# Gated linear attention plus state-space mixer with top-4 mixture of experts

A Trainium2 kernel in raw Bass, and a series of changes to it. Each change is traced through the code, then its result is given.

The kernel normalises 16 meta rows and 256 tokens, projects them through weights held in `ring`, runs a gated linear attention branch and a state-space branch, projects their mix, and then applies 32 experts with the four best chosen per token. Each engine has its own instruction stream inside one block: the sync engine streams weights, the tensor engine does matmuls and transposes into eight named PSUM banks, the scalar and vector engines evacuate and transform the results, and GPSIMD works on data in SBUF. Expert weights come in units, mostly through the eight slots of `ring`, four experts per round, and a dynamic loop handles experts with more than 64 tokens. All order between engines comes from explicit counting semaphores such as `w_landed`, `hT_ps`, `gath_ps` and `xT_dve`. Banks and buffers are reused many times, so a reuse by another engine needs a wait on the engine that used them last.

## The inputs

The reference program's inputs, by name, type and shape:

~~~text
x: float32 [1, 256, 1024]
meta_tokens: float32 [16, 1024]
ln_in_g: float32 [1024]
ln_in_b: float32 [1024]
w_in: float32 [1, 1024, 3096]
gla_w_a2: float32 [1, 16, 256]
gla_b_a: float32 [1, 256]
gla_norm_g: float32 [1, 512]
ssd_conv_w: float32 [1, 4, 1024]
ssd_conv_b: float32 [1, 1024]
ssd_dt_bias: float32 [1, 8]
ssd_a_log: float32 [1, 8]
ssd_d: float32 [1, 8]
ssd_norm_g: float32 [1, 512]
w_out: float32 [1, 1024, 1024]
ln1_g: float32 [1, 1024]
ln1_b: float32 [1, 1024]
router_w: float32 [1, 1024, 32]
router_b: float32 [1, 32]
moe_w_gate: float32 [1, 32, 1024, 1024]
moe_w_up: float32 [1, 32, 1024, 1024]
moe_b_gate: float32 [1, 32, 1024]
moe_b_up: float32 [1, 32, 1024]
moe_w_down: float32 [1, 32, 1024, 1024]
moe_b_down: float32 [1, 32, 1024]
ln2_g: float32 [1, 1024]
ln2_b: float32 [1, 1024]
~~~

## The kernel

This version passes the check below. Parts that the changes do not touch are left out, as marked.

~~~python
import concourse.bass as bass
from concourse import mybir
from contextlib import ExitStack
F32 = mybir.dt.float32
BF16 = mybir.dt.bfloat16
I32 = mybir.dt.int32
U32 = mybir.dt.uint32
ALU = mybir.AluOpType
ACT = mybir.ActivationFunctionType
AX_X = mybir.AxisListType.X
P = 128
D = 1024
KT = D // P
SEQ = 256
NT = SEQ // P
META = 16
TOK = META + SEQ
CHUNK = 64
NCH = SEQ // CHUNK
GKEY, GVAL, GH, GDK, GDV, GRANK = 256, 512, 4, 64, 128, 16
TAU = 16.0
SIN, SHD, SHEADS, SGRP, SST, NCONV = 512, 64, 8, 2, 128, 4
XBC = SIN + 2 * SGRP * SST
XC = XBC // P
NE, FF = 32, 1024
LIMIT, SALPHA = 7.0, 1.702
DN_ALPHA = 2.0 ** 0.25
LN_EPS, RMS_EPS = 1e-5, 1e-6
C_Q, C_K, C_V, C_OG, C_A1, C_Z = 0, 256, 512, 1024, 1536, 1552
C_XBC, C_DT = C_Z + SIN, C_Z + SIN + XBC
MH = (slice(0, META), slice(64, 64 + META))
MH1 = 64 + META
SR = 64 + GRANK + SHEADS
HK, HV = GKEY // 2, GVAL // 2
RING = 8
UW = 4096
HW = UW // 2
RPP = UW // FF
UPE = 3 * D * FF // (P * UW)
UPM = UPE // 3
UNROLL = 4
ROUNDS = NE // UNROLL
SPARE = 3
SL = 64
NJ = SEQ // SL
MAXX = NT * P * 4 // SL
W_ORDER = [C_XBC + 256 * i for i in range(4)] + [C_K, C_V, C_V + 256, C_Q, C_Z, C_Z + 256, C_OG, C_OG + 256]
U_XBC, U_K, U_V, U_Q, U_Z, U_OG, U_OUT = 0, 4, 5, 7, 8, 10, 12
def build(nc, x, meta, ln_in_g, ln_in_b, w_in, gla_w_a2, gla_b_a, gla_norm_g, ssd_conv_w, ssd_conv_b,
          ssd_dt_bias, ssd_a_log, ssd_d, ssd_norm_g, w_out, ln1_g, ln1_b, router_w, router_b,
          w_gate, w_up, b_gate, b_up, w_down, b_down, ln2_g, ln2_b, out):
    with ExitStack() as ctx:
        def sb(name, shape, dt=F32):
            return ctx.enter_context(nc.sbuf_tensor(name, shape, dt))
        def sem(name):
            return ctx.enter_context(nc.semaphore(name))
        ring = sb("ring", [P, RING, UW])
        arena = sb("arena", [P, 19392 + NT * D + HW])
        bank = [ctx.enter_context(nc.psum_tensor(f"bank{i}", [P, 512], F32)) for i in range(8)]
# ... lines 60 to 93 left out
        CT = cut(12736, SGRP, SEQ)
# ... lines 95 to 119 left out
        GT = arena[96:96 + NE, 15296:15296 + SEQ]
# ... lines 121 to 179 left out
        gsum = sm(NT)
        eps = sm(1)
        gq = sm(2, 4)
        bq = sm(2, 4)
        ident = sb("ident", [P, P])
        tri = sb("tri", [P, P])
        residual = tri
        ones = sb("ones", [P, P])
        x_in = [sem(f"x_in{t}") for t in range(NT)]
        meta_in, params_in, small_in, lnin_in, normg_in = sem("meta_in"), sem("params_in"), sem("small_in"), sem("lnin_in"), sem("normg_in")
        ln1_in, ln2_in, bias_in, late_in, out_done = sem("ln1_in"), sem("ln2_in"), sem("bias_in"), sem("late_in"), sem("out_done")
        w_landed = [sem(f"w_landed{n}") for n in range(12)]
        landed = [sem(f"landed{s}") for s in range(RING)]
        spare_in, wout_in = sem("spare_in"), sem("wout_in")
        unit_used = sem("unit_used")
        consts, zeroed, pads = sem("consts"), sem("zeroed"), sem("pads")
        pe_step, dve_step, act_step, pool_step, xstep = sem("pe_step"), sem("dve_step"), sem("act_step"), sem("pool_step"), sem("xstep")
        var_in, rstd_in, nmr_m, nmr_0 = sem("var_in"), sem("rstd_in"), sem("nmr_m"), sem("nmr_0")
        hat_m, hat_0, hat_1 = sem("hat_m"), sem("hat_0"), sem("hat_1")
        pcol_ps, pcol_ok, hT_ps, hT_act, hT_dve, h_ok = sem("pcol_ps"), sem("pcol_ok"), sem("hT_ps"), sem("hT_act"), sem("hT_dve"), sem("h_ok")
        conv_ps, conv, csig_ok, silu, cT_ps, cT_ok = sem("conv_ps"), sem("conv"), sem("csig_ok"), sem("silu"), sem("cT_ps"), sem("cT_ok")
        sT_ps, sT_ok, dtT_ps, dtx_ok, dt_e, dt_ok = sem("sT_ps"), sem("sT_ok"), sem("dtT_ps"), sem("dtx_ok"), sem("dt_e"), sem("dt_ok")
        dsum_ps, dsum_ok, wx_ok, y1_ok = sem("dsum_ps"), sem("dsum_ok"), sem("wx_ok"), sem("y1_ok")
# ... lines 203 to 220 left out
        def linker(eng, s):
            n = [0]
            def link(ins):
                n[0] += 1
                ins.then_inc(s, 1)
                eng.wait_ge(s, n[0])
            return link
        def unit_src(e, u):
            m, q = (w_gate, w_up, w_down)[u // UPM], u % UPM
            rows = slice(q * RPP * P, (q + 1) * RPP * P)
            return m[0, e, rows, :].rearrange("(p k) n -> p (k n)", k=RPP) if isinstance(e, int) else \
                m[0, bass.ds(e, 1), rows, :].rearrange("a (p k) n -> p (a k n)", k=RPP)
        def half_src(e, u, j):
            m, q = (w_gate, w_up, w_down)[u // UPM], u % UPM
            rows = slice(q * RPP * P, (q + 1) * RPP * P)
            return m[0, e, rows, :].rearrange("(p j k) n -> p j (k n)", j=2, k=RPP // 2)[:, j, :]
        def slot(s):
            return ring[:, s, :].rearrange("p (k n) -> p k n", k=RPP)
        def w_unit(n):
            return ring[:, n // 2, (n % 2) * HW:(n % 2 + 1) * HW].rearrange("p (k n) -> p k n", k=KT)
        def unit_dst(v):
            return v.rearrange("p k n -> p (k n)")
        def shuffled(v):
            return v.rearrange("p (q a s k) -> p q a s k", a=2, s=P, k=2)
        def natural(v):
            return v.rearrange("p (q s a k) -> p q a s k", a=2, s=P, k=2)
        def row_group(v, kt):
            return shuffled(v)[:, kt // RPP, kt % RPP // 2, :, kt % 2]
        def ring_at(it, i):
            if isinstance(it, int) and it == ROUNDS - 1:
                return None if i < SPARE else i - SPARE
            return i
        def hT_bank(kt):
            return bank[(4, 5, 6, 7, 0, 1, 2, 3)[kt]][:, 3:3 + TOK]
        block = ctx.enter_context(nc.Block())
        @block.sync
        def _(sp):
            for t in range(NT):
                sp.dma_start(xh[:, t, :], x[0, t * P:(t + 1) * P, :]).then_inc(x_in[t], 16)
            for n, c0 in enumerate(W_ORDER):
                sp.dma_start(w_unit(n), w_in[0, :, c0:c0 + 256].rearrange("(k p) n -> p k n", p=P)).then_inc(w_landed[n], 16)
                if n == 7:
                    sp.dma_start(w_small[:, :, 0:GRANK], w_in[0, :, C_A1:C_A1 + GRANK].rearrange("(k p) n -> p k n", p=P)).then_inc(small_in, 16)
# ... lines 264 to 267 left out
                    sp.dma_start(w_a2e[24:25, :], gla_b_a).then_inc(small_in, 16)
                    sp.dma_start(dtb, ssd_dt_bias.broadcast_to([P, SHEADS])).then_inc(small_in, 16)
                    sp.dma_start(alog, ssd_a_log.broadcast_to([P, SHEADS])).then_inc(small_in, 16)
                    sp.dma_start(dskip, ssd_d.broadcast_to([P, SHEADS])).then_inc(small_in, 16)
            sp.dma_start(lnbc[:, 0, :], ln_in_g.rearrange("(a n) -> a n", a=1).broadcast_to([P, D])).then_inc(lnin_in, 16)
            sp.dma_start(lnbc[:, 1, :], ln_in_b.rearrange("(a n) -> a n", a=1).broadcast_to([P, D])).then_inc(lnin_in, 16)
            sp.dma_start(normg[:, 0:GVAL], gla_norm_g.broadcast_to([P, GVAL])).then_inc(normg_in, 16)
            sp.dma_start(normg[:, GVAL:D], ssd_norm_g.broadcast_to([P, SIN])).then_inc(normg_in, 16)
            for n in range(4):
                sp.dma_start(w_unit(U_OUT + n), w_out[0, :, 256 * n:256 * n + 256].rearrange("(k p) n -> p k n", p=P)).then_inc(wout_in, 16)
            w_used = [((conv_ps, 4),), ((conv_ps, 8),), ((k_ps, 1), (v_ps, 3)), ((q_ps, 1),), ((z_ps, 2),), ((og_ps, 2),),
                      ((wout_ps, 3),), ((wout_ps, 4),)]
            def load_spare(h):
                sp.dma_start(unit_dst(spare[h]), half_src(NE - UNROLL, h // 2, h % 2)).then_inc(spare_in, 16)
            load_spare(0)
            def experts(it):
                first = isinstance(it, int) and it == 0
                for i in range(UPE * UNROLL):
                    at = ring_at(it, i)
# ... lines 287 to 335 left out
        def _(pool):
# ... lines 337 to 344 left out
            nc.gpsimd.memset(tri[CHUNK:P, 0:CHUNK], 0.0).then_inc(consts, 1)
            pool.wait_ge(rstd_in, 1)
            y, v, w = rstd[0:META, 2:3], vtmp[0:META, 2:3], vnew[0:META, 2:3]
            link(nc.gpsimd.tensor_scalar(v, mv[0:META, 2, 1:2], LN_EPS, None, ALU.add))
# ... lines 349 to 352 left out
            link(nc.gpsimd.tensor_tensor(w, mv[0:META, 2, 0:1], y, ALU.mult))
            nc.gpsimd.tensor_scalar(nmr[0:META, 2:3], w, -1.0, None, ALU.mult).then_inc(nmr_m, 1)
            for c in range(XC):
                pool.wait_ge(csig_ok, c + 1)
# ... lines 357 to 394 left out
            by_row = lambda v: v.unsqueeze(2).broadcast_to([P, KT, NE])
            link(nc.gpsimd.tensor_tensor(rwb[:, :].rearrange("p (k e) -> p k e", k=KT), rw[:, :, :], by_row(pcol[:, 64:72]), ALU.mult))
            nc.gpsimd.tensor_tensor(rw[:, :, :], rw[:, :, :], by_row(pcol[:, 56:64]), ALU.mult)
            for n in (4 * NE, 2 * NE, NE):
                ins = nc.gpsimd.tensor_tensor(rwb[:, 0:n], rwb[:, 0:n], rwb[:, n:2 * n], ALU.add)
                if n > NE:
                    link(ins)
            ins.then_inc(rw_ok, 1)
        @block.scalar
        def _(act):
            link = linker(act, act_step)
            act.dma_start(metah[:, :], meta).then_inc(meta_in, 16)
            act.dma_start(prow[0:8, :], ln_in_g.rearrange("(c p) -> c p", p=P)).then_inc(params_in, 16)
            act.dma_start(prow[8:16, :], ln_in_b.rearrange("(c p) -> c p", p=P)).then_inc(params_in, 16)
            act.dma_start(prow[16:48, :], ssd_conv_w[0].rearrange("j (c p) -> (j c) p", p=P)).then_inc(params_in, 16)
            act.dma_start(prow[48:56, :], ssd_conv_b[0].rearrange("(c p) -> c p", p=P)).then_inc(params_in, 16)
            act.dma_start(prow[56:64, :], ln1_g[0].rearrange("(c p) -> c p", p=P)).then_inc(params_in, 16)
            act.dma_start(prow[64:72, :], ln1_b[0].rearrange("(c p) -> c p", p=P)).then_inc(params_in, 16)
            nc.scalar.preload_act_table_set("natural_log_exp_and_others")
            def inv_sqrt(src, dst, wait_for, n, done):
                act.wait_ge(wait_for, n)
                link(nc.scalar.activation(dst, src, ACT.Ln))
                nc.scalar.activation(dst, dst, ACT.Exp, scale=-0.5).then_inc(done, 1)
            def mixT_evac(b, kt):
                nc.scalar.activation(mixT[:, kt:kt + 2, :].rearrange("p a n -> p (a n)"), b[:, :], ACT.Copy).then_inc(mixT_act, 1)
            def inv_std(t, n, m):
                act.wait_ge(var_in, n)
                link(nc.scalar.activation(rstd[0:m, t:t + 1], mv[0:m, t, 1:2], ACT.Ln, bias=eps[0:m, 0:1]))
                nc.scalar.activation(rstd[0:m, t:t + 1], rstd[0:m, t:t + 1], ACT.Exp, scale=-0.5).then_inc(rstd_in, 1)
            inv_std(2, 1, META)
            act.wait_ge(nmr_m, 1)
            nc.scalar.activation(metah[:, :], metah[:, :], ACT.Identity, bias=nmr[0:META, 2:3], scale=rstd[0:META, 2:3]).then_inc(hat_m, 1)
            inv_std(0, 2, P)
            inv_std(1, 3, P)
            act.wait_ge(nmr_0, 1)
            nc.scalar.activation(xh[:, 0, :], xh[:, 0, :], ACT.Identity, bias=nmr[:, 0:1], scale=rstd[:, 0:1]).then_inc(hat_0, 1)
            act.wait_ge(pcol_ok, 1)
            for kt in range(0, KT, 2):
                act.wait_ge(hT_ps, kt + 1)
                nc.scalar.activation(hT[:, kt, :], hT_bank(kt), ACT.Identity, bias=pcol[:, 8 + kt:9 + kt],
                                     scale=pcol[:, kt:kt + 1]).then_inc(hT_act, 1)
            def c_evac(c):
                act.wait_ge(cT_ps, c + 1)
                b = bank[7] if c % 2 == 0 else bank[3]
                dst, at = (xs, c * P) if c < 4 else (Bt, (c - 4) * P)
                nc.scalar.activation(dst[:, 0:NT, at:at + P], b[:, 0:2 * P].rearrange("p (t n) -> p t n", t=NT), ACT.Copy)
                nc.scalar.activation(dst[0:META, 2, at:at + P], b[0:META, 2 * P:3 * P], ACT.Copy).then_inc(cT_ok, 1)
            for c in range(XC):
                act.wait_ge(conv, c + 1)
# ... lines 444 to 449 left out
            nc.scalar.activation(sT[0:24, :], bank[0][0:24, 0:TOK], ACT.Copy)
            nc.scalar.activation(sT[64:SR, :], bank[0][64:SR, 0:TOK], ACT.Copy).then_inc(sT_ok, 1)
            act.wait_ge(dtx_ok, 1)
            act.wait_ge(small_in, 128)
# ... lines 454 to 456 left out
            link(nc.scalar.activation(flat(dt_a), flat(dt_a), ACT.Exp, scale=-1.0))
            nc.scalar.activation(flat(dt_b), flat(dt_a), ACT.Ln, bias=1.0).then_inc(dt_e, 1)
            act.wait_ge(la_ps, 1)
            tmpf = tmp[:, :, :].rearrange("p t n -> p (t n)")
# ... lines 461 to 472 left out
            nc.scalar.activation(dt_w[0:META, 2, :], bank[6][0:META, 16:24], ACT.Exp, scale=TAU)
            nc.scalar.activation(flat(decs), bank[6][:, 32:64], ACT.Exp).then_inc(dsum_ok, 1)
            act.wait_ge(D_ps, 1)
            nc.scalar.activation(tmpf, bank[2][:, :], ACT.Exp)
            for m in MH:
                nc.scalar.activation(expD[m, :], bank[0][m, 0:HK], ACT.Exp)
            nc.scalar.activation(decg, bank[0][:, GKEY:GKEY + 8], ACT.Exp, scale=1.0 / TAU).then_inc(D_ok, 1)
            act.wait_ge(h_ok, NT)
            act.dma_start(lnbc[:, 0, :], ln1_g.broadcast_to([P, D])).then_inc(ln1_in, 16)
            act.dma_start(lnbc[96:96 + NE, 1, :], ln1_b.broadcast_to([NE, D])).then_inc(ln1_in, 16)
            act.dma_start(gq, ln1_g[0].rearrange("(q s k) -> s q k", q=2, k=4)).then_inc(ln1_in, 16)
            act.dma_start(bq, ln1_b[0].rearrange("(q s k) -> s q k", q=2, k=4)).then_inc(ln1_in, 16)
            for t in range(NT):
                act.wait_ge(v_ps, t + 1)
                nc.scalar.activation(v_t[:, t, :], bank[(5, 7)[t]][:, :], ACT.Copy).then_inc(v_ok, 1)
            act.wait_ge(v_ps, 3)
            for m in MH:
                ins = nc.scalar.activation(v_m[m, :], bank[3][m, 0:HV], ACT.Copy)
            ins.then_inc(v_ok, 1)
            act.wait_ge(q_ps, 1)
            nc.scalar.activation(qT[:, :, :].rearrange("p a n -> p (a n)"), bank[5][:, :], ACT.Copy, scale=GDK ** -0.5).then_inc(q_ok, 1)
            for t in range(NT):
                act.wait_ge(z_ps, t + 1)
# ... lines 496 to 528 left out
            def og_sigmoid(t):
                act.wait_ge(og_ps, t + 1)
                nc.scalar.activation(og[:, t, :], bank[(6, 7)[t]][:, :], ACT.Sigmoid).then_inc(og_sig, 1)
# ... lines 532 to 540 left out
            for t in range(NT):
                act.wait_ge(var1, t + 1)
                link(nc.scalar.activation(rstd[:, t:t + 1], mv[:, t, 1:2], ACT.Ln, bias=eps[:, 0:1]))
                nc.scalar.activation(rstd[:, t:t + 1], rstd[:, t:t + 1], ACT.Exp, scale=-0.5).then_inc(rstd1, 1)
                for half in range(2):
                    act.wait_ge(h1T_ps, 2 * t + half + 1)
                    nc.scalar.activation(h1T[:, 4 * half:4 * half + 4, t * P:(t + 1) * P],
                                         bank[((0, 5), (6, 7))[t][half]][:, :].rearrange("p (k n) -> p k n", k=4), ACT.Copy).then_inc(h1T_ok, 1)
                act.wait_ge(rstd_ok, t + 1)
                for q in range(2):
# ... lines 551 to 558 left out
            def xT_evac(g, half, b, dst, done, upto=4):
                act.wait_ge(gath_ps, g + 1)
                if done is not None:
                    act.wait_ge(u_ps, done)
                for k in range(upto):
                    ins = nc.scalar.activation(dst[:, k, :], b[:, k * P:(k + 1) * P], ACT.Identity, bias=bq[:, half, k:k + 1],
                                               scale=gq[:, half, k:k + 1])
                ins.then_inc(xT_ok, 1)
            def tile(n, par, first, second, ahead, tail):
                act.wait_ge(a_ok, n + 1)
                nc.scalar.activation(s_c, a_c, ACT.Sigmoid, scale=SALPHA).then_inc(sig_ok, 1)
                if first:
                    act.wait_ge(GT_ps, 1)
                    nc.scalar.activation(GT, bank[7][96:96 + NE, 0:SEQ], ACT.Copy).then_inc(GT_ok, 1)
                act.wait_ge(selT_ps, n + 1)
                if not (first or second):
                    act.wait_ge(scat[1], n if tail else n - 1)
                nc.scalar.activation(selGT[par], bank[6][:, 0:SEQ], ACT.Copy).then_inc(selGT_ok, 1)
                act.wait_ge(hidT_ps, n + 1)
                if not first:
                    act.wait_ge(d_ps, n)
                nc.scalar.activation(hidT[:, :, :].rearrange("p c n -> p (c n)"), bank[4][:, :], ACT.Copy).then_inc(hidT_ok, 1)
                if ahead is not None:
                    xT_evac(n + 2, par, bank[7], xB if par else xA[ahead], n + 1)
# ... lines 583 to 589 left out
            for k in range(UNROLL):
                tile(NE - UNROLL + k, k % 2, False, False, 1 - k // 2 if k < UNROLL - 2 else None, False)
            act.wait_ge(list_ok, 1)
            nx = act.value_load(xcount[0:1, 0:1], min_val=0, max_val=MAXX)
            with act.If(nx > 0):
                with act.Fori(0, nx) as i:
                    xT_evac(i * 2 + NE, 0, bank[7], xA[0], i + NE)
                    xT_evac(i * 2 + (NE + 1), 1, bank[6], xB, None)
                    tile(i + NE, 0, False, False, None, True)
            inv_sqrt(vtmp[:, 0:NT], rstd[:, 0:NT], var2, 1, rstd2)
            for t in range(NT):
                act.wait_ge(fin, 2 * t + 2)
                act.dma_start(out[0, t * P:(t + 1) * P, 512:D], z2[:, t, 512:D]).then_inc(out_done, 16)
            act.wait_ge(out_done, 16 * 2 * NT)
        @block.tensor
        def _(pe):
            link = linker(pe, pe_step)
            mm = nc.tensor.matmul
            tr = nc.tensor.transpose
            def keep_clock(b, n):
                for _ in range(n):
                    mm(b[:, 0:P], ident[:, :], ident[:, :], start=True, stop=True)
            def wslot(n, kt, a=0, b=256):
                return w_unit(n)[:, kt, a:b]
            pe.wait_ge(consts, 3)
            keep_clock(bank[0], 26)
            pe.wait_ge(params_in, 96)
            tr(bank[3][:, 0:72], prow[:, :], ident[0:72, 0:72]).then_inc(pcol_ps, 1)
            keep_clock(bank[0], 4)
            pe.wait_ge(pads, 1)
            pe.wait_ge(hat_m, 1)
            for kt in range(KT):
                if kt == 7:
                    pe.wait_ge(pcol_ok, 1)
                tr(hT_bank(kt)[:, 0:META], metah[:, kt * P:(kt + 1) * P], ident[0:META, 0:META])
            pe.wait_ge(hat_0, 1)
            for kt in range(KT):
                tr(hT_bank(kt)[:, META:META + P], xh[:, 0, kt * P:(kt + 1) * P], ident[:, :])
            pe.wait_ge(hat_1, 1)
            for kt in range(KT):
                tr(hT_bank(kt)[:, META + P:TOK], xh[:, 1, kt * P:(kt + 1) * P], ident[:, :]).then_inc(hT_ps, 1)
            def c_transposes(c):
                b = bank[7] if c % 2 == 0 else bank[3]
                pe.wait_ge(silu, c + 1)
                if c == 0:
                    pe.wait_ge(pcol_ok, 1)
                if c >= 2:
                    pe.wait_ge(cT_ok, c - 1)
                src = cacc[:, c % 2, :]
                for t in range(NT):
                    tr(b[:, t * P:(t + 1) * P], src[:, META + t * P:META + (t + 1) * P], ident[:, :])
                tr(b[0:META, 2 * P:3 * P], src[:, 0:META], ident[:, :]).then_inc(cT_ps, 1)
            for c in range(XC):
                n = U_XBC + c // 2
                pe.wait_ge(w_landed[n], 16)
                if c >= 3:
                    pe.wait_ge(conv, c - 2)
# ... lines 647 to 659 left out
            def token_major(outs, n):
                for t in range(NT):
                    for kt in range(KT):
                        ins = mm(outs[t], hT[:, kt, META + t * P:META + (t + 1) * P], wslot(n, kt), start=kt == 0, stop=kt == KT - 1)
                return ins
            def meta_rows(dst, cols, slots):
                for kt in range(KT):
                    for m, (n, a) in zip(MH, slots):
                        ins = mm(dst[m, :], hT[:, kt, 0:META], wslot(n, kt, a, a + cols), start=kt == 0, stop=kt == KT - 1)
                return ins
            pe.wait_ge(w_landed[U_K], 16)
            pe.wait_ge(conv, 7)
            token_major([bank[4][:, t * 256:(t + 1) * 256] for t in range(NT)], U_K)
# ... lines 673 to 682 left out
            ins.then_inc(la_ps, 1)
            pe.wait_ge(w_landed[U_V], 16)
            pe.wait_ge(conv, 8)
            pe.wait_ge(cT_ok, 6)
# ... lines 687 to 709 left out
            ins.then_inc(D_ps, 1)
            pe.wait_ge(w_landed[U_V + 1], 16)
            n = U_V + 1
            for dst, at in ((bank[5], META), (bank[7], META + P)):
# ... lines 714 to 730 left out
            for c in range(3):
                ssd_update(c)
            pe.wait_ge(w_landed[U_Q], 16)
            pe.wait_ge(v_ok, 1)
            for i in range(2):
# ... lines 736 to 765 left out
            for hf in range(2):
                n = U_Z + hf
                pe.wait_ge(w_landed[n], 16)
                for t in range(NT):
                    for kt in range(KT):
# ... lines 771 to 799 left out
            def mix_transposes(b, src, kts):
                for j, kt in enumerate(kts):
                    for t in range(NT):
                        at = (kt % 4) * P
                        ins = tr(b[:, j * SEQ + t * P:j * SEQ + (t + 1) * P], src[:, t, at:at + P], ident[:, :])
                ins.then_inc(mixT_ps, 1)
            for hf in range(2):
                n = U_OG + hf
                pe.wait_ge(w_landed[n], 16)
                for t in range(NT):
                    for kt in range(KT):
# ... lines 811 to 817 left out
            def out_part(t, kts, nb, first):
                b = bank[((1, 4), (2, 3))[t][nb]]
                for kt in kts:
                    ins = mm(b[:, :], mixT[:, kt, t * P:(t + 1) * P],
                             ring[:, U_OUT // 2 + nb, :].rearrange("p (a k n) -> p a k n", a=2, k=KT)[:, :, kt, :],
                             start=first and kt == kts[0], stop=(not first) and kt == kts[-1], skip_group_check=True)
                if not first:
                    ins.then_inc(wout_ps, 1)
            def h1_transposes(t):
                pe.wait_ge(cen, t + 1)
                for half in range(2):
                    b = bank[((0, 5), (6, 7))[t][half]]
                    for j in range(4):
                        kt = half * 4 + j
                        ins = tr(b[:, j * P:(j + 1) * P], xh[:, t, kt * P:(kt + 1) * P], ident[:, :])
                    ins.then_inc(h1T_ps, 1)
            def logits(t, half):
                pe.wait_ge(h1T_ok, 2 * t + half + 1)
                for kt in range(4 * half, 4 * half + 4):
                    ins = mm(bank[(4, 2)[t]][:, 0:NE], h1T[:, kt, t * P:(t + 1) * P], rw[:, kt, :], start=kt == 0, stop=kt == KT - 1)
                if half:
                    ins.then_inc(logit_ps, 1)
            def residual_part(t, h):
                mm(bank[2 * t + h][:, :], residual[:, :], cg[t][:, h * 512:(h + 1) * 512], start=True, stop=False, skip_group_check=True)
            pe.wait_ge(wout_in, 64)
            pe.wait_ge(mixT_act, 2)
            for nb in range(2):
                out_part(0, (4, 5, 6, 7), nb, True)
            pe.wait_ge(mix_o, 2)
            mix_transposes(bank[6], og, (0, 1))
            mix_transposes(bank[7], og, (2, 3))
            for nb in range(2):
                out_part(1, (4, 5, 6, 7), nb, True)
            pe.wait_ge(mixT_act, 3)
# ... lines 852 to 875 left out
            def counts():
                for t in range(NT):
                    ins = mm(bank[5][0:1, 0:NE], ones_b[:, 0:1], maskb[:, t, :], start=t == 0, stop=t == 1)
                ins.then_inc(count_ps, 1)
            def gate_transposes():
                pe.wait_ge(gate_ok, 1)
                for t in range(NT):
                    ins = mm(bank[7][96:96 + NE, t * P:(t + 1) * P], gate[:, t, :], ident[:, :], start=True, stop=True)
                ins.then_inc(GT_ps, 1)
            def bias_sums():
                pe.wait_ge(GT_ok, 1)
                pe.wait_ge(bdn_ok, 1)
                for t in range(NT):
                    for h in range(2):
                        mm(bank[2 * t + h][:, :], GT[:, t * P:(t + 1) * P], b_dn[:, h * 512:(h + 1) * 512], start=False, stop=False,
                           skip_group_check=True)
            def gather_part(t, half, banks):
                for k in range(4):
                    ins = mm(banks[k][:, k * P:(k + 1) * P], row_group(h1p[:, t, :], 4 * half + k), sel[:, t, :],
                             start=t == 0 and (k == 0 or banks[k] is not banks[k - 1]), stop=t == 1, skip_group_check=True)
                return ins
            def gather(g, pair, half, b):
                pe.wait_ge(sel_ok, pair + 1)
                for k in range(4):
                    for t in range(NT):
                        ins = mm(b[:, k * P:(k + 1) * P], row_group(h1p[:, t, :], 4 * half + k), sel[:, t, :], start=t == 0, stop=t == 1)
                ins.then_inc(gath_ps, 1)
            def scatter(n, t, par):
                pe.wait_ge(selGT_ok, n + 1)
                pe.wait_ge(yd_ok, n + 1)
                for h in range(2):
                    ins = mm(bank[2 * t + h][:, :], selGT[par][h * SL:(h + 1) * SL, t * P:(t + 1) * P], y_s[h * SL:(h + 1) * SL, :],
                             start=False, stop=False, skip_group_check=True)
                ins.then_inc(scat[t], 1)
            def tile(n, par, first, unit_at, arrived, pp, gathers, scatters):
                def hidden(m, b, free, done):
                    if not first:
                        pe.wait_ge(free, n)
                    elif m == 0:
                        pe.wait_ge(xT_dve, 1)
                    for h in range(2):
                        mm(b[h * SL:(h + 1) * SL, :], oh[:, par, :], bparts[:, m, h * 512:(h + 1) * 512], start=True, stop=False)
                    for q in range(UPM):
                        arrived(UPM * m + q)
                        for k in range(RPP):
                            kt = RPP * q + k
                            if first and m == 0 and k == 0:
                                pe.wait_ge(xT_ok, q + 1)
                            for h in range(2):
                                ins = mm(b[h * SL:(h + 1) * SL, :], (xA[pp], xB)[q][:, k, par * SL:(par + 1) * SL],
                                         unit_at(UPM * m + q, k)[:, h * 512:(h + 1) * 512], start=False, stop=kt == KT - 1)
                        ins.then_inc(done if q == UPM - 1 else unit_used, 1)
                pe.wait_ge(oh_ok, n + 1)
                hidden(0, bank[4], hidT_ok, g_ps)
                if first:
                    gate_transposes()
                    for h in range(2):
                        residual_part(1, h)
                else:
                    pe.wait_ge(yd_ok, n)
                pe.wait_ge(selG_ok, n + 1)
                for t in range(NT):
                    ins = tr(bank[6][:, t * P:(t + 1) * P], selG[:, par, t, :], ident[:, :])
                ins.then_inc(selT_ps, 1)
                if first:
                    pe.wait_ge(list_ok, 1)
                hidden(1, bank[5], u_ok, u_ps)
                if scatters:
                    scatter(n - 1, 0, 1 - par)
                if first:
                    pe.wait_ge(GT_ok, 1)
                if gathers is not None:
                    gather(*gathers, bank[7])
                pe.wait_ge(hid_ok, n + 1)
                for c in range(4):
                    ins = tr(bank[4][:, c * P:(c + 1) * P], row_group(u_c, c), ident[:, :])
                ins.then_inc(hidT_ps, 1)
                if scatters:
                    scatter(n - 1, 1, 1 - par)
                pe.wait_ge(selGT_ok, n + 1)
                pe.wait_ge(hidT_ok, n + 1)
                for q in range(UPM):
                    arrived(2 * UPM + q)
                    for k in range(RPP):
                        kt = RPP * q + k
                        for h in range(2):
                            ins = mm(bank[6][h * SL:(h + 1) * SL, :], hidT[:, kt % 4, (kt // 4) * SL:(kt // 4 + 1) * SL],
                                     unit_at(2 * UPM + q, k)[:, h * 512:(h + 1) * 512], start=kt == 0, stop=kt == KT - 1)
                    ins.then_inc(d_ps if q == UPM - 1 else unit_used, 1)
            def experts(it):
                for k in range(UNROLL):
                    def unit_at(u, r):
                        at = ring_at(it, UPE * k + u)
                        return spare[2 * u + r // 2][:, r % 2, :] if at is None else slot(at % RING)[:, r, :]
                    def arrived(u):
                        at = ring_at(it, UPE * k + u)
                        if at is None:
                            pe.wait_ge(spare_in, 16 * 2 * SPARE)
                        else:
                            pe.wait_ge(landed[at % RING], it * (UPE * UNROLL // RING * 16) + (1 + at // RING) * 16)
# ... lines 976 to 1009 left out
                    def arrived(u):
                        uses = (NE * UPE - SPARE + RING - 1 - u) // RING
                        pe.wait_ge(landed[u], i * 16 + (uses + 1) * 16)
# ... lines 1013 to 1016 left out
        def _(dve):
# ... lines 1018 to 1030 left out
            def refine(y, v, t):
                link(tt(t, y, y, ALU.mult))
                link(tt(t, t, v, ALU.mult))
                link(ts(t, t, -0.5, 1.5, ALU.mult, ALU.add))
                link(tt(y, y, t, ALU.mult))
            counted = [0]
            def moments(src, n, t):
                for i in range(2):
                    last = nc.vector.bn_stats(stats[0:n, i, :], src[:, i * 512:(i + 1) * 512])
                link(last)
                counted[0] += 1
                nc.vector.bn_aggr(mv[0:n, t, :], stats[0:n, :, :]).then_inc(var_in, 1)
                dve.wait_ge(var_in, counted[0])
            dve.wait_ge(meta_in, 16)
            moments(metah[:, :], META, 2)
            for t in range(NT):
                dve.wait_ge(x_in[t], 16)
                moments(xh[:, t, :], P, t)
            dve.wait_ge(pcol_ps, 1)
            copy(pcol, bank[3][:, 0:72]).then_inc(pcol_ok, 1)
            for t in range(NT):
                link(ts(vtmp[:, t:t + 1], mv[:, t, 1:2], LN_EPS, None, ALU.add))
                dve.wait_ge(rstd_in, t + 2)
                refine(rstd[:, t:t + 1], vtmp[:, t:t + 1], vnew[:, t:t + 1])
                if t == 0:
                    stt(nmr[:, 0:1], mv[:, 0, 0:1], -1.0, rstd[:, 0:1], ALU.mult, ALU.mult).then_inc(nmr_0, 1)
            ts(xh[:, 1, :], xh[:, 1, :], mv[:, 1, 0:1], rstd[:, 1:2], ALU.subtract, ALU.mult).then_inc(hat_1, 1)
            dve.wait_ge(pcol_ok, 1)
            for kt in range(1, KT, 2):
                dve.wait_ge(hT_ps, kt + 1)
                ts(hT[:, kt, :], hT_bank(kt), pcol[:, kt:kt + 1], pcol[:, 8 + kt:9 + kt], ALU.mult, ALU.add).then_inc(hT_dve, 1)
            dve.wait_ge(pads, 1)
            for c in range(XC):
# ... lines 1064 to 1142 left out
            link(ts(rm[:, 0:4], ssy, 1.0 / 256, RMS_EPS, ALU.mult, ALU.add))
            ts(rm[:, 4:12], sso, 1.0 / GDV, RMS_EPS, ALU.mult, ALU.add).then_inc(rms_in, 1)
            dve.wait_ge(rms, 1)
            dve.wait_ge(rms_in, 1)
# ... lines 1147 to 1178 left out
            def add_mix(t, nb):
                dve.wait_ge(wout_ps, 2 * t + nb + 1)
                at = slice(nb * 512, (nb + 1) * 512)
                link(stt(xh[:, t, at], xh[:, t, at], DN_ALPHA, bank[((1, 4), (2, 3))[t][nb]][:, :], ALU.mult, ALU.add))
                return nc.vector.bn_stats(stats[:, nb, :], xh[:, t, at])
            def centre(t):
                nc.vector.bn_aggr(mv[:, t, :], stats[:, :, :]).then_inc(var1, 1)
                dve.wait_ge(var1, t + 1)
                ts(xh[:, t, :], xh[:, t, :], mv[:, t, 0:1], None, ALU.subtract).then_inc(cen, 1)
                link(ts(vtmp[:, t:t + 1], mv[:, t, 1:2], LN_EPS, None, ALU.add))
                dve.wait_ge(rstd1, t + 1)
# ... lines 1190 to 1195 left out
            def scaled(t):
                dve.wait_ge(cen, t + 1)
                stt(cg[t][:, :], xh[:, t, :], rstd[:, t:t + 1], lnbc[:, 0, :], ALU.mult, ALU.mult).then_inc(cg_ok, 1)
            def choose(t):
                dve.wait_ge(logit_ps, t + 1)
                link(stt(logit[:, t, :], bank[(4, 2)[t]][:, 0:NE], rstd[:, t:t + 1], rbb[:, :], ALU.mult, ALU.add))
                link(nc.vector.max(top8[:, t, :], logit[:, t, :]))
                link(nc.vector.memset(top8[:, t, 4:8], 3.0e38))
                link(nc.vector.match_replace(rep[:, t, :], top8[:, t, :], logit[:, t, :], -3.0e38))
                tt(maskb[:, t, :], rep[:, t, :], logit[:, t, :], ALU.not_equal).then_inc(mask_ok, 1)
            def place(t):
                dve.wait_ge(pos_ps, t + 1)
                dve.wait_ge(mask_ok, t + 1)
                link(tt(posm[:, t, :], bank[(5, 3)[t]][:, 0:NE], maskb[:, t, :], ALU.mult))
                return tt(sel[:, t, :].rearrange("p (i s) -> p i s", i=2), iota[:, 0, 0:SL].unsqueeze(1).broadcast_to([P, 2, SL]),
                          posm[:, t, 0:2].unsqueeze(2).broadcast_to([P, 2, SL]), ALU.is_equal)
# ... lines 1212 to 1225 left out
            choose(1)
            ts(gmax, top8[:, :, 0], -1.0, None, ALU.mult).then_inc(top_ok, 1)
            place(1).then_inc(sel_ok, 1)
            ts(oh[:, 0, :], ones[0:96, 0:SL], eid[0:96, 0:1], None, ALU.mult).then_inc(oh_ok, 1)
            dve.wait_ge(gexp, 1)
            for t in range(NT):
                ins = stt(gate[:, t, :], exps[:, t, :], 1.0, maskb[:, t, :], ALU.mult, ALU.mult, accum_out=gsum[:, t:t + 1])
            link(ins)
            dve.wait_ge(gath_ps, 1)
            for k in (2, 3):
                ins = ts(xA[0][:, k, :], bank[4][:, k * P:(k + 1) * P], gq[:, 0, k:k + 1], bq[:, 0, k:k + 1], ALU.mult, ALU.add)
            ins.then_inc(xT_dve, 1)
            link(nc.vector.reciprocal(gsum, gsum))
            for t in range(NT):
                ins = ts(gate[:, t, :], gate[:, t, :], gsum[:, t:t + 1], None, ALU.mult)
            ins.then_inc(gate_ok, 1)
            dve.wait_ge(gate_ok, 1)
            def slots_of(j):
                return iota[:, j, :] if isinstance(j, int) else iota[:, bass.ds(j, 1), :].rearrange("p a s -> p (a s)")
            def column(e):
                return slice(e, e + 1) if isinstance(e, int) else bass.ds(e, 1)
# ... lines 1247 to 1255 left out
            def weigh(done, e, par, j=0):
                if done is not None:
                    dve.wait_ge(selT_ps, done)
                    dve.wait_ge(u_ps, done)
                if not isinstance(e, int) or e:
                    ts(oh[:, par, :], ones[0:96, 0:SL], eid[0:96, column(e)], None, ALU.mult).then_inc(oh_ok, 1)
                for t in range(NT):
                    ins = ts(selG[:, par, t, :], slots_of(j), posm[:, t, column(e)], gate[:, t, column(e)], ALU.is_equal, ALU.mult)
                ins.then_inc(selG_ok, 1)
            weigh(None, 0, 0)
            dve.wait_ge(count_ps, 1)
            for j in range(1, NJ):
                ins = ts(flag[:, j - 1, :], bank[5][0:1, 0:NE], float(SL * j), None, ALU.is_gt)
            link(ins)
            flagf = flag[:, :, :].rearrange("p j e -> p (j e)")
            link(nc.vector.tensor_tensor_scan(rank, flagf, ones[0:1, 0:3 * NE], 0.0, ALU.add, ALU.mult))
            copy(xcount, rank[:, 3 * NE - 1:3 * NE]).then_inc(list_ok, 1)
            def tile(n, par, first, after, pair):
                if pair is not None:
                    select(n + 2, pair, 2)
                if after is not None:
                    weigh(None if first else n, after, 1 - par)
                dve.wait_ge(g_ps, n + 1)
                ts(shuffled(a_c)[:, 0, :, :, :], natural(bank[4][:, :])[:, 0, :, :, :], LIMIT, None, ALU.min).then_inc(a_ok, 1)
                dve.wait_ge(u_ps, n + 1)
                if not first:
                    dve.wait_ge(hidT_ps, n)
                ts(shuffled(u_c)[:, 0, :, :, :], natural(bank[5][:, :])[:, 0, :, :, :], LIMIT, -LIMIT, ALU.min, ALU.max).then_inc(u_ok, 1)
                dve.wait_ge(sig_ok, n + 1)
                tt(a_c, a_c, s_c, ALU.mult).then_inc(as_ok, 1)
                dve.wait_ge(u_ok, n + 1)
                dve.wait_ge(as_ok, n + 1)
                stt(u_c, u_c, 1.0, a_c, ALU.add, ALU.mult).then_inc(hid_ok, 1)
                dve.wait_ge(d_ps, n + 1)
                if not first:
                    dve.wait_ge(scat[1], n)
                copy(y_s, bank[6][:, :]).then_inc(yd_ok, 1)
            for k in range(UNROLL):
                tile(k, k % 2, k == 0, k + 1, k + 2 if k % 2 == 0 else None)
# ... lines 1295 to 1304 left out
                def lx(ins):
                    link_x[0] += 1
                    ins.then_inc(xstep, 1)
                    dve.wait_ge(xstep, link_x[0])
# ... lines 1309 to 1324 left out
            for t in range(NT):
# ... lines 1326 to 1329 left out
                link(nc.vector.bn_aggr(mv[:, t, :], stats[:, :, :]))
            ts(vtmp[:, 0:NT], mv[:, 0:NT, 1], LN_EPS, None, ALU.add).then_inc(var2, 1)
            for t in range(NT):
                for h in range(2):
# ... lines 1334 to 1339 left out
            for t in range(NT):
                for h in range(2):
                    at = slice(h * 512, (h + 1) * 512)
                    stt(z2[:, t, at], z2[:, t, at], rstd[:, t:t + 1], lnbc[:, 1, at], ALU.mult, ALU.add).then_inc(fin, 1)
_INS = ["x", "meta_tokens", "ln_in_g", "ln_in_b", "w_in", "gla_w_a2", "gla_b_a", "gla_norm_g", "ssd_conv_w", "ssd_conv_b",
        "ssd_dt_bias", "ssd_a_log", "ssd_d", "ssd_norm_g", "w_out", "ln1_g", "ln1_b", "router_w", "router_b",
        "moe_w_gate", "moe_w_up", "moe_b_gate", "moe_b_up", "moe_w_down", "moe_b_down", "ln2_g", "ln2_b"]
def kernel(**inputs):
# ... lines 1348 to 1352 left out
    for name in _INS:
        a = np.ascontiguousarray(inputs[name])
        arrays[f"in_{name}"] = a
        args.append(nc.dram_tensor(f"in_{name}", a.shape, mybir.dt.from_np(a.dtype), kind="ExternalInput").ap())
    args.append(nc.dram_tensor("out_h", (1, SEQ, D), F32, kind="ExternalOutput").ap())
# ... lines 1358 to 1360 left out
~~~

## The check

Each version is built for the chip and then run in the instruction-level simulator with its race detector on. The run must end, and the outputs must be finite and agree with the reference within bounds. A version can fail by a data race (a PSUM bank conflict among them), a semaphore race, a deadlock, NaN or inf, wrong values, a read of memory that it has not written, or a refusal by the build. The simulator fills memory that was never written with NaN and refuses most reads of bytes that still belong to an earlier tile.

## Change 1, to the kernel above

~~~diff
--- before.py
+++ after.py
@@ -190,7 +190,7 @@
         ln1_in, ln2_in, bias_in, late_in, out_done = sem("ln1_in"), sem("ln2_in"), sem("bias_in"), sem("late_in"), sem("out_done")
         w_landed = [sem(f"w_landed{n}") for n in range(12)]
         landed = [sem(f"landed{s}") for s in range(RING)]
-        spare_in, wout_in = sem("spare_in"), sem("wout_in")
+        spare_in = sem("spare_in")
         unit_used = sem("unit_used")
         consts, zeroed, pads = sem("consts"), sem("zeroed"), sem("pads")
         pe_step, dve_step, act_step, pool_step, xstep = sem("pe_step"), sem("dve_step"), sem("act_step"), sem("pool_step"), sem("xstep")
@@ -274,7 +274,7 @@
             sp.dma_start(normg[:, 0:GVAL], gla_norm_g.broadcast_to([P, GVAL])).then_inc(normg_in, 16)
             sp.dma_start(normg[:, GVAL:D], ssd_norm_g.broadcast_to([P, SIN])).then_inc(normg_in, 16)
             for n in range(4):
-                sp.dma_start(w_unit(U_OUT + n), w_out[0, :, 256 * n:256 * n + 256].rearrange("(k p) n -> p k n", p=P)).then_inc(wout_in, 16)
+                sp.dma_start(w_unit(U_OUT + n), w_out[0, :, 256 * n:256 * n + 256].rearrange("(k p) n -> p k n", p=P)).then_inc(w_landed[n], 16)
             w_used = [((conv_ps, 4),), ((conv_ps, 8),), ((k_ps, 1), (v_ps, 3)), ((q_ps, 1),), ((z_ps, 2),), ((og_ps, 2),),
                       ((wout_ps, 3),), ((wout_ps, 4),)]
             def load_spare(h):
@@ -622,6 +622,7 @@
                 if kt == 7:
                     pe.wait_ge(pcol_ok, 1)
                 tr(hT_bank(kt)[:, 0:META], metah[:, kt * P:(kt + 1) * P], ident[0:META, 0:META])
+            keep_clock(bank[1], 0)
             pe.wait_ge(hat_0, 1)
             for kt in range(KT):
                 tr(hT_bank(kt)[:, META:META + P], xh[:, 0, kt * P:(kt + 1) * P], ident[:, :])
@@ -839,7 +840,8 @@
                     ins.then_inc(logit_ps, 1)
             def residual_part(t, h):
                 mm(bank[2 * t + h][:, :], residual[:, :], cg[t][:, h * 512:(h + 1) * 512], start=True, stop=False, skip_group_check=True)
-            pe.wait_ge(wout_in, 64)
+            for n in range(4):
+                pe.wait_ge(w_landed[n], 32)
             pe.wait_ge(mixT_act, 2)
             for nb in range(2):
                 out_part(0, (4, 5, 6, 7), nb, True)
~~~

The change removes `wout_in`, has the four `w_out` loads increment `w_landed[0]` to `w_landed[3]`, makes the tensor engine wait for 32 on each, and adds a `keep_clock` call with count zero. Two things are to be checked: whether each wait for 16 on `w_landed[n]` still means the first load landed, and whether the waits for 32 cover every `w_out` unit that `out_part` reads.

In the `W_ORDER` loop the load of `w_unit(n)` adds 16 to `w_landed[n]`. The `w_out` loads now add a second 16 to `w_landed[0]` to `w_landed[3]`. Between the loop and those loads the sync engine's lines are four more `dma_start` calls, for `lnbc` and `normg`, so both loads of one semaphore can be in flight together. The tensor engine's `pe.wait_ge(w_landed[n], 16)` before the first projection accepts any 16 of the 32.

The Trainium skill's page "DMA: Bandwidth & Descriptors" says that up to 16 DMA engines each post their own +1, and that two transfers in flight on one semaphore can fill each other's count. One DMA engine can have posted 2 while another has posted 0. The wait then passes with part of `w_unit(0)` missing.

The waits for 32 do hold: 16 + 16 is the whole total, and n = 0 to 3 stand for units 12 to 15, ring slots 6 and 7, which `out_part` reads. `keep_clock(bank[1], 0)` issues nothing. The semaphore race is at the wait for 16.

Verdict: it fails with a semaphore race.

Result: the version failed with a semaphore race.

~~~text
SemaphoreRace: PE (I-989) waits for semaphore $112 w_landed0 >= 16, which can be met by SP (I-54) (incremented it to 16) and also by SP (I-79) (incremented it to 32): on hardware the wait may pass after either.
~~~

## Change 2, to the kernel above

~~~diff
--- before.py
+++ after.py
@@ -422,12 +422,12 @@
                 link(nc.scalar.activation(rstd[0:m, t:t + 1], mv[0:m, t, 1:2], ACT.Ln, bias=eps[0:m, 0:1]))
                 nc.scalar.activation(rstd[0:m, t:t + 1], rstd[0:m, t:t + 1], ACT.Exp, scale=-0.5).then_inc(rstd_in, 1)
             inv_std(2, 1, META)
+            inv_std(0, 2, P)
+            act.wait_ge(pcol_ps, 1)
+            nc.scalar.activation(pcol, bank[3][:, 0:72], ACT.Copy).then_inc(pcol_ok, 1)
+            inv_std(1, 3, P)
             act.wait_ge(nmr_m, 1)
-            nc.scalar.activation(metah[:, :], metah[:, :], ACT.Identity, bias=nmr[0:META, 2:3], scale=rstd[0:META, 2:3]).then_inc(hat_m, 1)
-            inv_std(0, 2, P)
-            inv_std(1, 3, P)
-            act.wait_ge(nmr_0, 1)
-            nc.scalar.activation(xh[:, 0, :], xh[:, 0, :], ACT.Identity, bias=nmr[:, 0:1], scale=rstd[:, 0:1]).then_inc(hat_0, 1)
+            nc.scalar.activation(metah[:, :], metah[:, :], ACT.Identity, bias=nmr[0:META, 0:1], scale=rstd[0:META, 2:3]).then_inc(hat_m, 1)
             act.wait_ge(pcol_ok, 1)
             for kt in range(0, KT, 2):
                 act.wait_ge(hT_ps, kt + 1)
@@ -596,6 +596,7 @@
                     xT_evac(i * 2 + NE, 0, bank[7], xA[0], i + NE)
                     xT_evac(i * 2 + (NE + 1), 1, bank[6], xB, None)
                     tile(i + NE, 0, False, False, None, True)
+            nc.scalar.preload_act_table_set("natural_log_exp_and_others")
             inv_sqrt(vtmp[:, 0:NT], rstd[:, 0:NT], var2, 1, rstd2)
             for t in range(NT):
                 act.wait_ge(fin, 2 * t + 2)
~~~

The change reorders the scalar engine's opening, adds a `pcol` copy there, takes the `metah` bias from column 0 of `nmr`, drops the `xh[:, 0, :]` normalisation and adds a table preload. Two things are to be checked: whether `hat_0` reaches the count the tensor engine waits for, and whether `nmr[0:META, 0:1]` holds the meta rows' bias, ordered before its read.

The dropped activation carried the increment of `hat_0`, and the tensor engine still executes `pe.wait_ge(hat_0, 1)`, so it would park there. `nmr[:, 0:1]` is token tile 0's bias, written by the vector engine, which signals `nmr_0`. The meta bias is column 2, written by GPSIMD, which signals `nmr_m`. Of these two signals the scalar engine waits for `nmr_m` only, so column 0 is the wrong bias and is unordered.

Both faults lie behind the new copy. It reads `bank[3][:, 0:72]` after `act.wait_ge(pcol_ps, 1)`, while the vector engine still runs `copy(pcol, bank[3][:, 0:72])` after its own wait on `pcol_ps`. One transpose releases both. The scalar engine's newest knowledge of vector work is `var_in` at 2, from `inv_std(0, 2, P)`, and the vector copy stands after the third `moments` call.

The Trainium skill's PSUM page forbids two engines on one bank and quadrant at once, reads included. `hat_m`, which the tensor engine needs before its `hat_0` wait, is posted after this copy, so the collision on bank 3 comes first.

Verdict: it fails with a data race.

Result: the version failed with a data race.

~~~text
PsumBankConflict: PSUM bank conflict (core 0): Activation READ(bank3) and the earlier DVE READ(bank3) both use PSUM bank 3, partitions 0-31, and nothing orders them: the earlier instruction is DVE instruction #18 and engine Activation is only synchronized with DVE instructions through #14. Two engines may not access one 2048-byte PSUM bank within the same 32-partition quadrant at the same time, reads included and whether or not their bytes overlap (here partitions 0-127 on DVE and 0-127 on Activation): the bank is one single-ported RAM per partition and the hardware does not arbitrate. On trn2 the NEFF runs to completion and NRT reports TRAINIUM_NC_ERROR_TYPE_PSUM_COLLISION (NRT_EXEC_COMPLETED_WITH_ERR, code 1004), a colliding read can return corrupted data and a colliding Activation or DVE write is mostly dropped; measured for every pairing of a PE write, an Activation read or write and a DVE read or write in one block, clean across quadrants and across banks. Order the two with a semaphore wait, or put them on different banks. (neuron-cc's scheduler fences such pairs, in a pass concourse does not run; Tile serializes the accesses to each PSUM bank.)
[cut]
~~~

## Change 3, to the kernel above

~~~diff
--- before.py
+++ after.py
@@ -404,34 +404,17 @@
         def _(act):
             link = linker(act, act_step)
             act.dma_start(metah[:, :], meta).then_inc(meta_in, 16)
-            act.dma_start(prow[0:8, :], ln_in_g.rearrange("(c p) -> c p", p=P)).then_inc(params_in, 16)
-            act.dma_start(prow[8:16, :], ln_in_b.rearrange("(c p) -> c p", p=P)).then_inc(params_in, 16)
-            act.dma_start(prow[16:48, :], ssd_conv_w[0].rearrange("j (c p) -> (j c) p", p=P)).then_inc(params_in, 16)
-            act.dma_start(prow[48:56, :], ssd_conv_b[0].rearrange("(c p) -> c p", p=P)).then_inc(params_in, 16)
-            act.dma_start(prow[56:64, :], ln1_g[0].rearrange("(c p) -> c p", p=P)).then_inc(params_in, 16)
-            act.dma_start(prow[64:72, :], ln1_b[0].rearrange("(c p) -> c p", p=P)).then_inc(params_in, 16)
-            nc.scalar.preload_act_table_set("natural_log_exp_and_others")
             def inv_sqrt(src, dst, wait_for, n, done):
                 act.wait_ge(wait_for, n)
                 link(nc.scalar.activation(dst, src, ACT.Ln))
                 nc.scalar.activation(dst, dst, ACT.Exp, scale=-0.5).then_inc(done, 1)
             def mixT_evac(b, kt):
                 nc.scalar.activation(mixT[:, kt:kt + 2, :].rearrange("p a n -> p (a n)"), b[:, :], ACT.Copy).then_inc(mixT_act, 1)
-            def inv_std(t, n, m):
-                act.wait_ge(var_in, n)
-                link(nc.scalar.activation(rstd[0:m, t:t + 1], mv[0:m, t, 1:2], ACT.Ln, bias=eps[0:m, 0:1]))
-                nc.scalar.activation(rstd[0:m, t:t + 1], rstd[0:m, t:t + 1], ACT.Exp, scale=-0.5).then_inc(rstd_in, 1)
-            inv_std(2, 1, META)
-            act.wait_ge(nmr_m, 1)
-            nc.scalar.activation(metah[:, :], metah[:, :], ACT.Identity, bias=nmr[0:META, 2:3], scale=rstd[0:META, 2:3]).then_inc(hat_m, 1)
-            inv_std(0, 2, P)
-            inv_std(1, 3, P)
-            act.wait_ge(nmr_0, 1)
-            nc.scalar.activation(xh[:, 0, :], xh[:, 0, :], ACT.Identity, bias=nmr[:, 0:1], scale=rstd[:, 0:1]).then_inc(hat_0, 1)
+            inv_sqrt(vtmp, rstd, var_in, 1, rstd_in)
             act.wait_ge(pcol_ok, 1)
             for kt in range(0, KT, 2):
                 act.wait_ge(hT_ps, kt + 1)
-                nc.scalar.activation(hT[:, kt, :], hT_bank(kt), ACT.Identity, bias=pcol[:, 8 + kt:9 + kt],
+                nc.scalar.activation(hT[:, kt, :], bank[kt % 4][:, 0:TOK], ACT.Identity, bias=pcol[:, 8 + kt:9 + kt],
                                      scale=pcol[:, kt:kt + 1]).then_inc(hT_act, 1)
             def c_evac(c):
                 act.wait_ge(cT_ps, c + 1)
~~~

The change removes the scalar engine's `prow` loads, table preload, `inv_std` calls and normalisations, adds one `inv_sqrt` over `vtmp` and `rstd`, and evacuates `hT` from `bank[kt % 4][:, 0:TOK]`. Two things are to be checked: whether `params_in`, `rstd_in`, `hat_m` and `hat_0` reach every awaited count, and whether the evacuation reads the banks and columns that the transposes wrote.

The six `prow` loads gave `params_in` its 96, so `pe.wait_ge(params_in, 96)` now sees 0 and `pcol_ps` is never posted. `rstd_in` gets one increment where the vector engine waits for 2 and 3, and the lines that raised `hat_m` and `hat_0` are gone. The transposes write banks 4, 6, 0 and 2 for even `kt`, in columns 3 to 274; the new evacuation reads banks 0, 2, 0 and 2 in columns 0 to 271. Counts and banks are both wrong.

An earlier line decides. `inv_sqrt(vtmp, rstd, var_in, 1, rstd_in)` needs only `var_in` at 1, which the vector engine posts in `moments(metah[:, :], META, 2)`, and the `metah` load remains. Its `Ln` then reads all of `vtmp`.

The vector engine writes `vtmp[:, t:t + 1]` behind `dve.wait_ge(pcol_ps, 1)`, which cannot pass. GPSIMD writes `vtmp[0:META, 2:3]` behind `pool.wait_ge(rstd_in, 1)`, an increment that this same `inv_sqrt` posts after its read. Neither writer can run before the read, so it takes unwritten memory before the parked engines matter.

Verdict: it reads memory that it has not written, or goes out of bounds.

Result: the version read memory that it had not written, or went out of bounds.

~~~text
RuntimeError: Attempt to read data for sbuf tensor small (id: 8) accessed memory that's uninitialized
~~~

## Change 4, to the kernel above

~~~diff
--- before.py
+++ after.py
@@ -608,14 +608,14 @@
             tr = nc.tensor.transpose
             def keep_clock(b, n):
                 for _ in range(n):
-                    mm(b[:, 0:P], ident[:, :], ident[:, :], start=True, stop=True)
+                    mm(b[:, 384:512], ident[:, :], ident[:, :], start=True, stop=True)
             def wslot(n, kt, a=0, b=256):
                 return w_unit(n)[:, kt, a:b]
             pe.wait_ge(consts, 3)
             keep_clock(bank[0], 26)
             pe.wait_ge(params_in, 96)
             tr(bank[3][:, 0:72], prow[:, :], ident[0:72, 0:72]).then_inc(pcol_ps, 1)
-            keep_clock(bank[0], 4)
+            keep_clock(bank[0], 10)
             pe.wait_ge(pads, 1)
             pe.wait_ge(hat_m, 1)
             for kt in range(KT):
~~~

The change moves the output of every `keep_clock` matmul from columns 0 to 127 of its bank to columns 384 to 511, and raises the second call's count from 4 to 10. Two things are to be checked: whether columns 384 to 511 hold no live data in any bank passed to `keep_clock`, and whether the added matmuls on `bank[0]` are ordered against every other engine's access to it.

The printed calls pass `bank[0]`, and both stand before the tensor engine's first transpose into that bank, `hT_bank(4)`. That transpose target is columns 3 to 274: 16 meta columns and two groups of 128 fill it completely, so `hT` takes nothing from `keep_clock` output. Columns 384 to 511 end exactly at the bank's 512 fp32 limit. With `start=True` the written-bits of the whole bank are cleared whichever columns are named, so the new columns change nothing there. Later full-width uses write for themselves: `h1_transposes` fills all 512 columns, and `residual_part` starts with `start=True`.

The six added matmuls stand between the `pcol_ps` transpose and `pe.wait_ge(pads, 1)`, exactly where four already stand. They carry no increment, and no count moves. Every wait ahead of the four is ahead of the ten. The scalar engine reads `hT_bank(4)` after `act.wait_ge(hT_ps, kt + 1)`, posted by later transposes, and the Trainium skill's TensorE page states that matmuls complete in program order. A bank conflict is judged by bank and quadrant, which the column move leaves unchanged.

Verdict: it passes the check.

Result: the version passed the check.

## Change 5, to the kernel above

~~~diff
--- before.py
+++ after.py
@@ -911,8 +911,6 @@
                 def hidden(m, b, free, done):
                     if not first:
                         pe.wait_ge(free, n)
-                    elif m == 0:
-                        pe.wait_ge(xT_dve, 1)
                     for h in range(2):
                         mm(b[h * SL:(h + 1) * SL, :], oh[:, par, :], bparts[:, m, h * 512:(h + 1) * 512], start=True, stop=False)
                     for q in range(UPM):
@@ -921,6 +919,7 @@
                             kt = RPP * q + k
                             if first and m == 0 and k == 0:
                                 pe.wait_ge(xT_ok, q + 1)
+                                pe.wait_ge(xT_dve, 1)
                             for h in range(2):
                                 ins = mm(b[h * SL:(h + 1) * SL, :], (xA[pp], xB)[q][:, k, par * SL:(par + 1) * SL],
                                          unit_at(UPM * m + q, k)[:, h * 512:(h + 1) * 512], start=False, stop=kt == KT - 1)
~~~

The change moves the tensor engine's wait on `xT_dve` in `hidden` from before the `bparts` matmuls to inside the unit loop, after the wait on `xT_ok`. Two things are to be checked: whether the `bparts` matmuls into `bank[4]` are ordered after the vector engine's reads of that bank, and whether every matmul reading blocks 2 and 3 of `xA[0]` follows the `xT_dve` wait.

For the first tile `hidden(0, bank[4], hidT_ok, g_ps)` skips the `free` wait, so the wait on `xT_dve` was what stood between the vector engine's reads and the `bparts` matmuls. Those matmuls write `b[h * SL:(h + 1) * SL, :]`, two halves of 64 partitions and all 512 columns of `bank[4]`, with `start=True`.

The wait still ahead of them is `pe.wait_ge(oh_ok, n + 1)`, here for 1. The vector engine posts that increment with `ts(oh[:, 0, :], ...)`, before it waits for `gexp` and `gath_ps` and before it reads `bank[4][:, k * P:(k + 1) * P]` for k = 2 and 3. `oh_ok` therefore says nothing about those reads. The `bparts` matmuls can overwrite columns 256 to 511 while or before the vector engine reads them, and both engines sit in the same bank and quadrants.

The second place holds. `RPP` is 4, so blocks 2 and 3 of `xA[0]` are k = 2 and 3 with q = 0, and the moved wait executes at k = 0 in front of them. The data race is on `bank[4]`, at the matmuls ahead of the moved wait.

Verdict: it fails with a data race.

Result: the version failed with a data race.

~~~text
PsumBankConflict: PSUM bank conflict (core 0): DVE READ(bank4) and the earlier PE WRITE(bank4) both use PSUM bank 4, partitions 0-31, and nothing orders them: the earlier instruction is PE instruction #493 and engine DVE is only synchronized with PE instructions through #482. Two engines may not access one 2048-byte PSUM bank within the same 32-partition quadrant at the same time, reads included and whether or not their bytes overlap (here partitions 0-63 on PE and 0-127 on DVE): the bank is one single-ported RAM per partition and the hardware does not arbitrate. On trn2 the NEFF runs to completion and NRT reports TRAINIUM_NC_ERROR_TYPE_PSUM_COLLISION (NRT_EXEC_COMPLETED_WITH_ERR, code 1004), a colliding read can return corrupted data and a colliding Activation or DVE write is mostly dropped; measured for every pairing of a PE write, an Activation read or write and a DVE read or write in one block, clean across quadrants and across banks. Order the two with a semaphore wait, or put them on different banks. (neuron-cc's scheduler fences such pairs, in a pass concourse does not run; Tile serializes the accesses to each PSUM bank.)
[cut]
~~~
